# A change to a kernel

A Trainium2 kernel in Tile. Each change is traced through the code before it is run; then its result is given, and at the end why.

## The inputs

From the reference program:

~~~python
D_MODEL = 1024
BATCH = 1
SEQ = 2048
DEPTH = 2
HEAD_DIM = 64
N_Q_HEADS = 8
N_KV_HEADS = 2
Q_PER_KV = N_Q_HEADS // N_KV_HEADS
ATTN_WIDTH = N_Q_HEADS * HEAD_DIM
KV_WIDTH = N_KV_HEADS * HEAD_DIM
WINDOW = 128
ATTN_BLOCK = 128
ROPE_DIM = HEAD_DIM // 4
ROPE_THETA = 500000.0
N_SG_GROUPS = 8
SG_GROUP_DIM = 64
SG_WIDTH = N_SG_GROUPS * SG_GROUP_DIM
SG_CHUNK = 128
EVEN_GATE_WIDTH = ATTN_WIDTH + SG_WIDTH
EVEN_SPLITS = tuple(int(s) for s in np.cumsum([ATTN_WIDTH, KV_WIDTH, KV_WIDTH, SG_WIDTH, SG_WIDTH]))
EVEN_IN_WIDTH = EVEN_SPLITS[-1] + EVEN_GATE_WIDTH
RNN_WIDTH = D_MODEL
RNN_HEADS = 8
RNN_HEAD_DIM = RNN_WIDTH // RNN_HEADS
CONV_WIDTH = 4
CONV_PAD = (2, 1)
RG_LRU_C = 8.0
ODD_IN_WIDTH = 2 * RNN_WIDTH
N_EVEN = (DEPTH + 1) // 2
N_ODD = DEPTH // 2
DEEPNORM_ALPHA = (2 * DEPTH) ** 0.25
DEEPNORM_BETA = (8 * DEPTH) ** -0.25
LN_EPS = 1e-5
NEG_INF = -1e30
kernel_name = "hybrid_swa_gmlp_rglru_deepnorm_encoder"
_first_inputs = setup_inputs
~~~

The reference program's inputs, by name, type and shape:

~~~text
x: float32 [1, 2048, 1024]
c: float32 [1, 1024]
positions: int32 [1, 2048]
ada_w: float32 [2, 1024, 3072]
ada_b: float32 [2, 3072]
ln_g: float32 [2, 1024]
ln_b: float32 [2, 1024]
ev_w_in: float32 [1, 1024, 2816]
ev_w_out: float32 [1, 1024, 1024]
ev_sink: float32 [1, 8]
ev_sg_ln_g: float32 [1, 512]
ev_sg_ln_b: float32 [1, 512]
ev_sg_w: float32 [1, 8, 128, 128]
ev_sg_b: float32 [1, 8, 128]
od_w_in: float32 [1, 1024, 2048]
od_conv_w: float32 [1, 4, 1024]
od_conv_b: float32 [1, 1024]
od_w_a: float32 [1, 2, 8, 128, 128]
od_b_a: float32 [1, 2, 1024]
od_w_x: float32 [1, 2, 8, 128, 128]
od_b_x: float32 [1, 2, 1024]
od_lam: float32 [1, 2, 1024]
od_w_out: float32 [1, 1024, 1024]
~~~

## The kernel

This version passes the check below. Parts that the changes do not touch are left out, as marked.

~~~python
from contextlib import ExitStack
import concourse.bass as bass
import concourse.tile as tile
from concourse import mybir
from concourse._compat import with_exitstack
F32 = mybir.dt.float32
F32R = mybir.dt.float32r
I32 = mybir.dt.int32
AF = mybir.ActivationFunctionType
ALU = mybir.AluOpType
AX = mybir.AxisListType
PSUM = bass.MemoryType.PSUM
DRAM = bass.MemoryType.DRAM
S = 2048
D = 1024
KD = D // 128
C = 512
NT = S // C
ALPHA = 4.0 ** 0.25
EPS = 1e-5
BIG = 8e30
INV_FREQ = (1.0, 0.1939227432012558, 0.03760603070259094, 0.007292664609849453, 0.0014142135623842478,
            0.00027424818836152554, 5.3182957344688475e-05, 1.0313385246263351e-05)
PI = 3.14159265358979323846
PI_CLAMP = 3.1415925
BATCH = 2
NEL = 5
PE_FROM = 14
XH = 1
XB = 2
# ... lines 31 to 72 left out
):
    nc = tc.nc
    act = nc.scalar.activation
    tt = nc.vector.tensor_tensor
    ts = nc.vector.tensor_scalar
    stt = nc.vector.scalar_tensor_tensor
    load = nc.sync.dma_start
    store = nc.sync.dma_start
    xs = x[0]
    left = nc.default_side
    right = "right" if left == "left" else "left"
    def pool(stack, name, side=None, bufs=1, space=None):
        kw = {} if space is None else {"space": space}
        if side is not None:
            kw["side"] = side
        return stack.enter_context(tc.tile_pool(name=name, bufs=bufs, reuse_waits="tile", **kw))
    const = pool(ctx, "const")
    dram = ctx.enter_context(tc.tile_pool(name="scratch", bufs=1, space=DRAM))
    h_d = []
    o_d = []
    for t in range(NT):
        h_d.append([])
        for i in range(2):
            hd = dram.tile([128, KD, C], F32, name=f"h_d{t}_{i}")
            h_d[t].append(hd)
        od = dram.tile([128, 4, C], F32, name=f"o_d{t}")
        o_d.append(od)
    x1_d = dram.tile([S, D], F32, name="x1_d")
    y_d = dram.tile([128, KD, S], F32, name="y_d")
    b_d = dram.tile([128, KD, S], F32, name="b_d")
    wo_d = []
    for i in range(16):
        wd = dram.tile([128, 2, C], F32, name=f"wo_d{i}")
        wo_d.append(wd)
    w_d = []
    for i in range(40):
        wd = dram.tile([128, 2, C], F32, name=f"w_d{i}")
        w_d.append(wd)
    ident = const.tile([128, 128], F32, name="ident")
    ident_r = const.tile([128, 128], F32R, name="ident_r")
    ones = const.tile([128, 128], F32, name="ones")
    nhalf = const.tile([128, 8], F32, name="nhalf")
    cond = const.tile([128, KD], F32, name="cond")
    vcol0 = const.tile([128, 56], F32, name="vcol0")
    vcol1 = const.tile([128, 88], F32, name="vcol1")
    shift = const.tile([128, 2, KD], F32, name="shift")
    scale = const.tile([128, 2, KD], F32, name="scale")
    psp = const.tile([128, 16], F32, name="psp")
    nsp = const.tile([128, 16], F32, name="nsp")
    hbx = const.tile([128, 16], F32, name="hbx")
    carry_f = const.tile([128, KD], F32, name="carry_f")
    halo_x = const.tile([128, KD, 4], F32, name="halo_x")
    halo_g = const.tile([128, KD, 2], F32, name="halo_g")
    first_h = const.tile([128, NT, KD], F32, name="first_h")
    first_a = const.tile([128, NT, KD], F32, name="first_a")
    def rsqrt_eps(dst, src, mul):
        n = dst.shape[-1]
        nc.gpsimd.tensor_scalar(out=dst, in0=src, scalar1=mul, scalar2=EPS, op0=ALU.mult, op1=ALU.add)
        nc.gpsimd.tensor_tensor(out=dst, in0=dst, in1=nhalf[:, 0:n], op=ALU.pow)
    def split(hi, lo, src):
        act(out=hi, in_=src, func=AF.Copy)
        tt(out=lo, in0=src, in1=hi.bitcast(F32), op=ALU.subtract)
    def mm3(ps, ahi, alo, bhi, blo, first, last):
        nc.tensor.matmul(ps, lhsT=ahi, rhs=bhi, start=first, stop=False)
        nc.tensor.matmul(ps, lhsT=ahi, rhs=blo, start=False, stop=False)
        nc.tensor.matmul(ps, lhsT=alo, rhs=bhi, start=False, stop=last)
    def bank(p, tag, shape=(128, C)):
        t = p.tile(list(shape), F32, tag=tag, name=tag)
        return t
    def modulation(mp, pp, tag, layer, part, n, gate=None):
        c0 = part * D + n * C
        acc = mp.tile([128, C], F32, tag="macc", bufs=2, name="macc")
        m = mp.m
        for k2 in range(KD // m):
            aw = mp.tile([128, m, C], F32, tag=tag, name="aw")
            load(out=aw, in_=ada_w[layer, k2 * m * 128:(k2 + 1) * m * 128, c0:c0 + C].rearrange(
                "(j p) n -> p j n", p=128))
            for j in range(m):
                k = m * k2 + j
                if k == 0:
                    ts(out=acc, in0=aw[:, j], scalar1=cond[:, 0:1], scalar2=None, op0=ALU.mult)
                else:
                    stt(out=acc, in0=aw[:, j], scalar=cond[:, k:k + 1], in1=acc, op0=ALU.mult, op1=ALU.add)
        ps = bank(*pp)
        if part == 2:
            brow = mp.tile([1, C], F32, tag="brow", bufs=1, name="brow")
            load(out=brow, in_=ada_b[layer:layer + 1, c0:c0 + C])
            tt(out=acc[0:1, :], in0=acc[0:1, :], in1=brow, op=ALU.add)
            nc.tensor.matmul(ps, lhsT=ones, rhs=acc, start=True, stop=True)
            act(out=gate[:, n * C:n * C + C], in_=ps, func=AF.Copy)
            return
        if layer == 0:
            pr, ks = slice(0, 128), slice(4 * n, 4 * n + 4)
            parts = acc.rearrange("p (k m) -> p k m", k=4)
        else:
            pr, ks = slice(64 * n, 64 * n + 64), slice(0, 8)
            parts = mp.tile([128, 8, 64], F32, tag="parts", bufs=1, name="parts")
            for a in range(2):
                nc.vector.tensor_copy(parts[:, :, 32 * a:32 * a + 32],
                                      acc[:, 256 * a:256 * a + 256].rearrange("p (k q) -> p k q", k=8))
        w = ks.stop - ks.start
        for k in range(w):
            nc.tensor.matmul(ps[pr, k:k + 1], lhsT=parts[:, k], rhs=ones[:, 0:1], start=True, stop=True)
        dst = (shift, scale)[part][pr, layer, ks]
        v0 = layer * 24 + part * 8
        bias = vcol0[pr, v0 + ks.start:v0 + ks.stop]
        if part == 1:
            stt(out=dst, in0=ps[pr, 0:w], scalar=1.0, in1=bias, op0=ALU.add, op1=ALU.add)
        else:
            tt(out=dst, in0=ps[pr, 0:w], in1=bias, op=ALU.add)
# ... lines 183 to 194 left out
    posi = st.tile([16, 128], I32, name="posi")
    load(out=posi, in_=positions.rearrange("o (b p) -> (o b) p", p=128))
    crow = st.tile([8, 128], F32, name="crow")
    load(out=crow, in_=c.rearrange("o (k p) -> (o k) p", p=128))
    nc.gpsimd.memset(ones, 1.0)
    nc.gpsimd.affine_select(out=ident, in_=ones, pattern=[[-1, 128]], compare_op=ALU.is_equal, fill=0.0,
                            base=0, channel_multiplier=1)
    nc.gpsimd.memset(nhalf, -0.5)
    vrow0 = st.tile([56, 128], F32, name="vrow0")
# ... lines 204 to 210 left out
    nsink = ap.tile([128, 8], F32, name="nsink")
# ... lines 212 to 215 left out
    class Ring:
        def __init__(self, p, q, tag, bufs, m):
            self.p, self.q, self.t, self.b, self.m = p, q, tag, bufs, m
        def tile(self, shape, dt, tag=None, bufs=None, name=None):
            if tag == "aw":
                r = self.p.tile(shape, dt, tag=self.t, bufs=self.b, name=name)
            else:
                r = self.q.tile(shape, dt, tag=tag, bufs=1, name=name)
            return r
    cos_t = ap.tile([128, 16, 8], F32, name="cos_t")
    sin_t = ap.tile([128, 16, 8], F32, name="sin_t")
    mask = ap.tile([128, 384], F32, name="mask")
    posf = st.tile([16, 128], F32, name="posf")
    nc.vector.tensor_copy(posf, posi)
    ps = bank(px, "px")
    nc.tensor.transpose(ps[:, 0:16], posf, ident[0:16, 0:16])
    ang = st.tile([128, 16, 8], F32, name="ang")
    for i in range(8):
        ts(out=ang[:, :, i], in0=ps[:, 0:16], scalar1=INV_FREQ[i], scalar2=None, op0=ALU.mult)
    angl = st.tile([128, 16, 8], F32, name="angl")
    turn = st.tile([128, 16, 8], F32, name="turn")
    tmp = st.tile([128, 16, 8], F32, name="tmp")
    nc.gpsimd.memset(angl, 0.0)
    magic = 12582912.0
    for lev in (1 << 20, 1 << 10, 1):
        ts(out=turn, in0=ang, scalar1=1.0 / (2.0 * PI * lev), scalar2=magic, op0=ALU.mult, op1=ALU.add)
        ts(out=turn, in0=turn, scalar1=-magic, scalar2=None, op0=ALU.add)
        for i, piece in enumerate(two_pi_pieces(lev)):
            dst = ang if i < 2 else angl
            stt(out=dst, in0=turn, scalar=-piece, in1=dst, op0=ALU.mult, op1=ALU.add)
    tt(out=ang, in0=ang, in1=angl, op=ALU.add)
    ts(out=turn, in0=ang, scalar1=PI, scalar2=-2.0 * PI, op0=ALU.is_gt, op1=ALU.mult)
    ts(out=tmp, in0=ang, scalar1=-PI, scalar2=2.0 * PI, op0=ALU.is_lt, op1=ALU.mult)
    tt(out=ang, in0=ang, in1=turn, op=ALU.add)
    tt(out=ang, in0=ang, in1=tmp, op=ALU.add)
    ts(out=ang, in0=ang, scalar1=PI_CLAMP, scalar2=-PI_CLAMP, op0=ALU.min, op1=ALU.max)
    act(out=sin_t, in_=ang, func=AF.Sin)
    stt(out=turn, in0=ang, scalar=-1.0, in1=ang, op0=ALU.mult, op1=ALU.max)
    ts(out=turn, in0=turn, scalar1=-1.0, scalar2=PI / 2.0, op0=ALU.mult, op1=ALU.add)
    act(out=cos_t, in_=turn, func=AF.Sin)
# ... lines 256 to 266 left out
    def k_place(n, p):
        if n not in kTs:
            kTs[n] = ap.tile([128, 4, 768], F32R, tag="kT", bufs=2, name="kT")
        return kTs[n][:, :, p * 128:p * 128 + 128]
    vts = {}
    NB = S // 128
# ... lines 273 to 275 left out
    def build(u, part=range(4)):
        t, uu = divmod(u, 2)
        hT = hTs.setdefault(u, ([], []))
        for k2 in part:
            xp = jp.tile([128, 2, 256], F32, tag="xp", bufs=2, name="xp")
            load(out=xp, in_=xs[u * 256:u * 256 + 256, k2 * 256:k2 * 256 + 256].rearrange("(b p) f -> p b f", p=128))
            hi = jp.tile([128, 2, 256], F32R, tag="act", bufs=18, name="hhi")
            lo = jp.tile([128, 2, 256], F32R, tag="act", bufs=18, name="hlo")
# ... lines 284 to 287 left out
            h = jp.tile([128, 2, 256], F32, tag="hm", bufs=2, name="hm")
            for j in range(2):
                k = 2 * k2 + j
                act(out=h[:, j], in_=ps[:, j], func=AF.Identity, scale=scale[:, 0, k:k + 1],
                    bias=shift[:, 0, k:k + 1])
            split(hi, lo, h)
            for j in range(2):
                hT[0].append(hi[:, j])
                hT[1].append(lo[:, j])
            for d, r in zip(h_d[t], (hi, lo)):
                store(out=d[:, 2 * k2:2 * k2 + 2, uu * 256:uu * 256 + 256], in_=r.bitcast(F32))
    def project(blk):
# ... lines 300 to 310 left out
        qk = ap.tile([128, 10, 64], F32, tag="qk", bufs=4, name="qk")
        qkb[blk] = qk
        act(out=qk[:, 8:10, :], in_=pk[:, 0:128].rearrange("p (h d) -> p h d", h=2), func=AF.Copy)
        vt = ap.tile([128, 128], F32, tag="vt", bufs=7, name="vt")
# ... lines 315 to 317 left out
        rot = ap.tile([128, 4, 10, 8], F32, tag="rot", bufs=2, name="rot")
# ... lines 319 to 331 left out
        ks = ap.tile([128, 4, 128], F32R, tag="ks", bufs=2, name="ks")
# ... lines 333 to 335 left out
        tt(out=ks[:, 2:4, :].rearrange("p k (u d) -> p k u d", u=2),
           in0=kf[:, :, None, :].to_broadcast([128, 2, 2, 64]), in1=kd.bitcast(F32), op=ALU.subtract)
# ... lines 338 to 348 left out
    def window(blk):
        lo_b = max(blk - 1, 0)
        return lo_b, min(blk + 2, NB) - lo_b
    def scores(blk):
# ... lines 353 to 355 left out
        W = nb * 128
# ... lines 357 to 360 left out
        qs = ap.tile([128, 8, 128], F32R, tag="qs", bufs=1, name="qs")
        qt = ap.tile([128, 8, 128], F32R, tag="qT", bufs=2, name="qT")
        nm = ap.tile([128, 8], F32, tag="nm", bufs=2, name="nm")
        rs = ap.tile([128, 8], F32, tag="rs", bufs=2, name="rs")
        es = ap.tile([128, 8], F32, tag="es", bufs=2, name="es")
        P = ap.tile([128, 8, 384], F32, tag="P", bufs=3, name="P")
# ... lines 367 to 395 left out
        T = (tail[-1] if tail and blk % 2 else tq).tile([128, 12, 256], F32, tag="T", bufs=1, name="T")
# ... lines 397 to 420 left out
    def values(blk):
# ... lines 422 to 430 left out
        o = ap.tile([128, 4, 128], F32, tag="oq", bufs=1, name="oq")
# ... lines 432 to 437 left out
    def split_w(ks):
        for k in ks:
            raw = st.tile([128, 768], F32, tag="raw", bufs=2, name="raw")
            load(out=raw, in_=ev_w_in[0, k * 128:k * 128 + 128, 0:768])
            split(wqh[:, k], wql[:, k], raw)
    wqh = jp.tile([128, KD, 768], F32R, name="wqh")
    wql = jp.tile([128, KD, 768], F32R, name="wql")
# ... lines 445 to 467 left out
    def act_pair():
        hi = cp.tile([128, 2, C], F32R, tag="act", bufs=12, name="ahi")
        lo = cp.tile([128, 2, C], F32R, tag="act", bufs=12, name="alo")
        return hi, lo
    def load_hT(t):
        hT = ([], [])
        for k2 in range(4):
            hi, lo = act_pair()
            nc.sync.dma_start(out=hi.bitcast(F32), in_=h_d[t][0][:, 2 * k2:2 * k2 + 2, :])
            nc.sync.dma_start(out=lo.bitcast(F32), in_=h_d[t][1][:, 2 * k2:2 * k2 + 2, :])
            for j in range(2):
                hT[0].append(hi[:, j])
                hT[1].append(lo[:, j])
        return hT
    pja = pool(sp, "pja", right, bufs=2, space=PSUM)
    def early_unit(c0, k):
        raw = ap.tile([128, C], F32, tag="qk", bufs=4, name="raw0")
        load(out=raw, in_=ev_w_in[0, k * 128:k * 128 + 128, c0:c0 + C])
        hl = cp.tile([128, 2, C], F32R, tag="hl", bufs=8, name="hl")
        split(hl[:, 0], hl[:, 1], raw)
        return hl
# ... lines 489 to 502 left out
    def after(ins, preds):
        for p in preds:
            tc.add_manual_dep(ins.ins, p.ins.name,
                              mybir.DependencyInfo(mybir.DependencyClass.NoSync, mybir.DependencyReason.DATA),
                              reason="table order")
    def wunit(srcs, perm=False):
        raw = tp.tile([128, C], F32, tag="raw", bufs=3, name="raw")
        for dst, src in srcs(raw):
            r = load(out=dst, in_=src)
        hl = cp.tile([128, 2, C], F32R, tag="hl", bufs=8, name="hl")
# ... lines 513 to 523 left out
    def banks():
        if turn is None:
            return [bank(pj, "pj") for _ in range(4)]
        r = []
        for _ in range(4):
            r.append(bank(*((pja, "pja"), (px, "px"), (pjb, "pjb"))[turn[0] % 6 // 2]))
            turn[0] += 1
        return r
    def job_cm(unit, hT):
        ps = banks()
        for k in range(KD):
            hl = unit(k)
            for i in range(4):
                sl = slice(i * 128, i * 128 + 128)
                mm3(ps[i], hl[:, 0, sl], hl[:, 1, sl], hT[0][k], hT[1][k], k == 0, k == KD - 1)
        return ps
    def job_tm(unit, hT, order=range(KD)):
        ps = banks()
        for i, k in enumerate(order):
            hl = unit(k)
            for b in range(4):
                sl = slice(b * 128, b * 128 + 128)
                mm3(ps[b], hT[0][k][:, sl], hT[1][k][:, sl], hl[:, 0], hl[:, 1], i == 0, i == KD - 1)
        return ps
    def norm_rows(p, z, dst, g_bc, b_bc, parts=1):
        st6 = p.tile([128, 2, 6], F32, tag="st6", bufs=2, name="st6")
        for n in range(2):
            nc.vector.bn_stats(st6[:, n, :], z[:, n * C:n * C + C])
        mv = p.tile([128, 2], F32, tag="mv", bufs=2, name="mv")
        nc.vector.bn_aggr(mv, st6.rearrange("p a b -> p (a b)"))
        rstd = p.tile([128, 1], F32, tag="rstd", bufs=2, name="rstd")
# ... lines 555 to 564 left out
    g_bc = bp.tile([128, D], F32, name="g_bc")
    b_bc = bp.tile([128, D], F32, name="b_bc")
    gate0 = bp.tile([128, D], F32, name="gate0")
    gate1 = bp.tile([128, D], F32, name="gate1")
    gates = (gate0, gate1)
    load(out=g_bc, in_=ln_g[0:1, :].broadcast_to([128, D]))
    load(out=b_bc, in_=ln_b[0:1, :].broadcast_to([128, D]))
    wsT = bp.tile([128, 8, 128], F32, name="wsT")
    bias_sg = bp.tile([128, 4, 128], F32, name="bias_sg")
    for g in range(2):
        wr = bp.tile([128, 4, 128], F32, tag="wsr", bufs=1, name="wsr")
        load(out=wr, in_=ev_sg_w[0, 4 * g:4 * g + 4].rearrange("g p q -> p g q"))
# ... lines 577 to 582 left out
        load(out=bias_sg[64 * u:64 * u + 64], in_=bs[u].broadcast_to([64, 4, 128]))
# ... lines 584 to 587 left out
    for i in range(4):
        stt(out=bias_sg[:, i, :], in0=ps[:, i * 128:i * 128 + 128], scalar=vcol0[:, 52 + i:53 + i],
            in1=bias_sg[:, i, :], op0=ALU.mult, op1=ALU.add)
    def cols(w, c0):
        return lambda k: (lambda raw: [(raw, w[k * 128:k * 128 + 128, c0:c0 + C])])
    def out_rows(w, c0):
        def f(k):
            if k < 4:
                return lambda raw: [(raw[64 * u:64 * u + 64], w[256 * u + 64 * k:256 * u + 64 * k + 64, c0:c0 + C])
                                    for u in range(2)]
            return lambda raw: [(raw, w[k * 128:k * 128 + 128, c0:c0 + C])]
        return f
    w0 = ev_w_in[0]
    w1 = ev_w_out[0]
    def put_y(y, slot, yt, yp):
        split(yp[0][:, slot % 2], yp[1][:, slot % 2], yt)
        y[0][slot] = yp[0][:, slot % 2]
        y[1][slot] = yp[1][:, slot % 2]
    def sgate(t, hT):
# ... lines 607 to 613 left out
        for b in range(4):
            pv = ps[b].rearrange("p (g d) -> p g d", g=8)
            mu = bp.tile([128, 8], F32, tag="mu", bufs=2, name="mu")
# ... lines 617 to 619 left out
            v = bp.tile([128, 8, 64], F32, tag="sv", bufs=5, name="sv")
# ... lines 621 to 623 left out
            sq = bp.tile([128, 8, 64], F32, tag="sq", bufs=2, name="sq")
            act(out=sq, in_=v, func=AF.Square)
            var = bp.tile([128, 8], F32, tag="var", bufs=2, name="var")
            nc.vector.tensor_reduce(out=var, in_=sq, axis=AX.X, op=ALU.add)
            rsqrt_eps(var, var, 1.0 / 64.0)
            tt(out=v, in0=v, in1=var[:, :, None].to_broadcast([128, 8, 64]), op=ALU.mult)
        gu = bp.tile([128, 4, C], F32, tag="gu", bufs=1, name="gu")
# ... lines 631 to 643 left out
        for i in range(4):
# ... lines 645 to 649 left out
            yt = bp.tile([128, 4, 128], F32, tag="yt", bufs=2, name="yt")
            stt(out=yt, in0=ps.rearrange("p (b n) -> p b n", b=4), scalar=vcol0[:, 48 + i:49 + i],
                in1=bias_sg[:, i:i + 1, :].to_broadcast([128, 4, 128]), op0=ALU.mult, op1=ALU.add)
            yt = yt.rearrange("p b n -> p (b n)")
            tt(out=yt, in0=yt, in1=gu[:, i], op=ALU.mult)
            if i % 2 == 0:
                yp = act_pair()
            put_y(y, 4 + i, yt, yp)
        ca = cols(w0, 1792)
        ps = job_cm(lambda k: wunit(ca(k), perm=True), hT)
        for i in range(4):
            o = bp.tile([128, C], F32, tag="o", bufs=2, name="o")
            load(out=o, in_=o_d[t][:, i, :])
            yt = bp.tile([128, C], F32, tag="yt", bufs=2, name="yt2")
            with tc.high_priority():
                act(out=yt, in_=ps[i], func=AF.Silu)
            tt(out=yt, in0=yt, in1=o, op=ALU.mult)
            if i % 2 == 0:
                yp = act_pair()
            put_y(y, i, yt, yp)
        return y
    def project_out(t, y):
        zt = []
        for b in range(4):
            z = bp.tile([128, D], F32, tag="z", bufs=5, name="z")
            load(out=z, in_=xs[t * C + b * 128:t * C + b * 128 + 128, :])
            zt.append(z)
        for n in range(2):
            cw = out_rows(w1, n * C)
            ps = job_tm(lambda k: wunit(cw(k)), y, (4, 5, 6, 7, 0, 1, 2, 3))
            for b in range(4):
                gz = bp.tile([128, C], F32, tag="gz", bufs=2, name="gz")
                with tc.high_priority():
                    tt(out=gz, in0=ps[b], in1=gate0[:, n * C:n * C + C], op=ALU.mult)
                zs = zt[b][:, n * C:n * C + C]
                stt(out=zs, in0=zs, scalar=ALPHA, in1=gz, op0=ALU.mult, op1=ALU.add)
        for b in range(4):
            r = t * C + b * 128
            norm_rows(bp, zt[b], x1_d[r:r + 128, :], g_bc, b_bc)
    def build1(t):
        hT = ([], [])
        for k2 in range(4):
            hi, lo = act_pair()
            if k2 % XH == 0:
                xp = tp.tile([128, 16, 64 * XH], F32, tag="xp", bufs=XB, name="xp")
                for a in range(4):
                    f0 = 256 * a + 64 * k2
                    load(out=xp[32 * a:32 * a + 32],
                         in_=x1_d[t * C:t * C + C, f0:f0 + 64 * XH].rearrange("(c i) f -> i c f", i=32))
            for j in range(2):
                k = 2 * k2 + j
                f0 = 32 * (k % (2 * XH))
                h = tp.tile([128, C], F32, tag="hm", bufs=2, name="hm")
                nc.vector.transpose(out=h.rearrange("p (c i) -> p c i", i=32), in_=xp[:, :, f0:f0 + 32])
                act(out=hi[:, j], in_=h, func=AF.Identity, scale=scale[:, 1, k:k + 1], bias=shift[:, 1, k:k + 1])
                ts(out=h, in0=h, scalar1=scale[:, 1, k:k + 1], scalar2=shift[:, 1, k:k + 1], op0=ALU.mult, op1=ALU.add)
                nc.gpsimd.tensor_tensor(out=lo[:, j], in0=h, in1=hi[:, j].bitcast(F32), op=ALU.subtract)
                hT[0].append(hi[:, j])
                hT[1].append(lo[:, j])
        return hT
    def prepare(i, pred):
        raw = bp.tile([128, C], F32, tag="praw", bufs=2, name="praw")
        hl = bp.tile([128, 2, C], F32R, tag="phl", bufs=2, name="phl")
        if i < 16:
            n, k = divmod(i, KD)
            after(load(out=raw, in_=od_w_out[0, k * 128:k * 128 + 128, n * C:n * C + C]), [pred])
            tt(out=raw, in0=raw, in1=gate1[:, n * C:n * C + C], op=ALU.mult)
            dst = wo_d[i]
        elif i < 48:
            n, k = divmod(i - 16, KD)
            rows = od_w_in[0].rearrange("(a k q) n -> k a q n", a=4, q=32)
            for a in range(4):
                after(load(out=raw[32 * a:32 * a + 32], in_=rows[k, a, :, n * C:n * C + C]), [pred])
            dst = w_d[i - 16]
        else:
            g = i - 48
            v = raw.rearrange("p (e m n) -> p e m n", e=2, m=2)
            after(load(out=v[:, :, 0, :], in_=od_w_a[0, :, g].rearrange("e i j -> i e j")), [pred])
            after(load(out=v[:, :, 1, :], in_=od_w_x[0, :, g].rearrange("e i j -> i e j")), [pred])
            dst = w_d[i - 16]
        split(hl[:, 0], hl[:, 1], raw)
        store(out=dst, in_=hl.bitcast(F32))
    def vectors1():
        vrow1 = bp.tile([88, 128], F32, name="vrow1")
        load(out=vrow1[0:32], in_=od_conv_w.rearrange("o j (k p) -> (o j k) p", p=128))
        load(out=vrow1[32:40], in_=od_conv_b.rearrange("o (k p) -> (o k) p", p=128))
        load(out=vrow1[40:56], in_=od_b_a.rearrange("o e (k p) -> (o e k) p", p=128))
        load(out=vrow1[56:72], in_=od_b_x.rearrange("o e (k p) -> (o e k) p", p=128))
        load(out=vrow1[72:88], in_=od_lam.rearrange("o e (k p) -> (o e k) p", p=128))
        ps = bank(pm, "pm")
        nc.tensor.transpose(ps[:, 0:88], vrow1, ident[0:88, 0:88])
        act(out=vcol1, in_=ps[:, 0:88], func=AF.Copy)
        lam = vcol1[:, 72:88]
        la = bp.tile([128, 16], F32, name="la")
        lb = bp.tile([128, 16], F32, name="lb")
        ly = bp.tile([128, 16], F32, name="ly")
        l2 = bp.tile([128, 16], F32, name="l2")
        ts(out=la, in0=lam, scalar1=-1.0, scalar2=None, op0=ALU.mult)
        tt(out=lb, in0=la, in1=lam, op=ALU.min)
        nc.gpsimd.memset(ly, 2.718281828459045)
        nc.gpsimd.tensor_tensor(out=lb, in0=ly, in1=lb, op=ALU.pow)
        ts(out=ly, in0=lb, scalar1=2.0, scalar2=None, op0=ALU.add)
        nc.vector.reciprocal(ly, ly)
        tt(out=ly, in0=ly, in1=lb, op=ALU.mult)
        tt(out=l2, in0=ly, in1=ly, op=ALU.mult)
# ... lines 755 to 758 left out
        tt(out=lb, in0=lb, in1=ly, op=ALU.mult)
        ts(out=lb, in0=lb, scalar1=2.0, scalar2=None, op0=ALU.mult)
        stt(out=lb, in0=la, scalar=0.0, in1=lb, op0=ALU.max, op1=ALU.add)
        ts(out=psp, in0=lb, scalar1=4.0, scalar2=None, op0=ALU.mult)
        ts(out=nsp, in0=lb, scalar1=-8.0, scalar2=None, op0=ALU.mult)
# ... lines 764 to 766 left out
    for t, (i0, i1) in enumerate(((0, 8), (8, 24), (24, 38), (38, 56))):
        for i in range(i0, i1):
            todo.append((48 * t + 48 * (i - i0 + 1) // (i1 - i0), order[i]))
    for t in range(NT):
        y = sgate(t, hT)
        for m in mods.get(t, []):
            modulation(Ring(bp, bp, "aw", 2, 2), (pm, "pm"), "aw", *m, gate=gates[m[0]])
        hT = load_hT(t + 1) if t + 1 < NT else build1(0)
        project_out(t, y)
        if t == 0:
            vectors1()
    sd.close()
    sp.close()
    turn = None
    pj = pool(sa, "pj1", bufs=5, space=PSUM)
    pm = pool(sa, "pm1", bufs=3, space=PSUM)
    se = ExitStack()
    rp = pool(se, "rnn", right)
    sf = ExitStack()
    fp = pool(sf, "front", left)
    tp = fp
    zero = fp.tile([128, 516], F32, name="zero")
    nc.gpsimd.memset(zero, 0.0)
    nc.gpsimd.memset(halo_x, 0.0)
    nc.gpsimd.memset(halo_g, 0.0)
    WM = 514
    def el(tag, bufs, dt=F32, w=WM):
        t = (rp if tag in ("G", "sg") else fp).tile([128, w], dt, tag=tag, bufs=bufs, name=tag)
        return t
    def el2(tag, bufs):
        t = rp.tile([128, 2, WM], F32, tag=tag, bufs=bufs, name=tag)
        return t
    def unit1(i):
        hl = cp.tile([128, 2, C], F32R, tag="hl", bufs=8, name="hl")
        nc.sync.dma_start(out=hl.bitcast(F32), in_=w_d[i])
        return hl
    def job1(hT, c0):
        return job_cm(lambda k: unit1(c0 // C * KD + k), hT)
    def span(t):
        j0 = 2 if t == 0 else 0
        return j0, (514 if t == NT - 1 else 512) - j0
    def x_job(t, hT, s):
        X = []
        for i, p in enumerate(job1(hT, s * C)):
# ... lines 811 to 814 left out
            nc.gpsimd.tensor_copy(xt[:, 0:4], halo_x[:, g, :])
            if t == NT - 1:
                nc.gpsimd.memset(xt[:, 516:518], 0.0)
            else:
# ... lines 819 to 822 left out
    def g_job(t, hT, s):
        G = []
        for i, p in enumerate(job1(hT, D + s * C)):
            g = 4 * s + i
            gt = el("G", 5)
            src = gt[:, 2:514]
            if t == NT - 1:
                src = p
            else:
                with tc.high_priority():
                    act(out=src, in_=p, func=AF.Copy)
            sg = el("sg", 2, w=C)
            r = act(out=sg, in_=src, func=AF.Tanh, scale=0.5)
            if t < NT - 1:
                after(r, state["last"])
                state["pend"].append(r)
            stt(out=gt[:, 2:514], in0=sg, scalar=1.0, in1=src, op0=ALU.add, op1=ALU.mult)
            nc.gpsimd.tensor_copy(gt[:, 0:2], halo_g[:, g, :])
            if t < NT - 1:
                nc.gpsimd.tensor_copy(halo_g[:, g, :], gt[:, 512:514])
            G.append(gt)
        return G
    def front(t, s, X):
        j0, W = span(t)
        w = slice(j0, j0 + W)
        pieces = [(j0, W)] if W <= C else [(0, 256), (256, W - 256)]
        res = []
        for g0 in range(0, 4, BATCH):
            sig, tab, root = [], state["pend"], []
            state["pend"] = []
            ra, T, ii = {}, {}, {}
            for i in range(g0, g0 + BATCH):
                g = 4 * s + i
# ... lines 856 to 859 left out
                for j in range(1, 4):
                    stt(out=xc[:, w], in0=xt[:, j0 + j:j0 + j + W], scalar=vcol1[:, 8 * j + g:8 * j + g + 1],
                        in1=xc[:, w], op0=ALU.mult, op1=ALU.add)
                xhi = el("xhi", 2, F32R)
                xlo = el("xlo", 2, F32R)
                split(xhi[:, w], xlo[:, w], xc[:, w])
                hl = rp.tile([128, 2, C], F32R, tag="hg", bufs=2, name="hg")
                nc.sync.dma_start(out=hl.bitcast(F32), in_=w_d[32 + g])
                ra[i] = el2("ra", NEL)
                T[i] = el2("T", NEL)
                ii[i] = el2("ii", NEL)
                for e in range(2):
                    q = 8 * e + g
                    for m in range(2):
                        for p0, n in pieces:
                            p = bank(pm, "pm")
                            sl = slice((2 * e + m) * 128, (2 * e + m) * 128 + 128)
                            mm3(p[:, 0:n], hl[:, 0, sl], hl[:, 1, sl], xhi[:, p0:p0 + n], xlo[:, p0:p0 + n], True,
                                True)
                            if m == 0:
                                r = act(out=ra[i][:, e, p0:p0 + n], in_=p[:, 0:n], func=AF.Sigmoid,
                                        bias=vcol1[:, 40 + q:41 + q])
                                after(r, state["last"])
                                sig.append(r)
                            else:
                                r = act(out=ii[i][:, e, p0:p0 + n], in_=p[:, 0:n], func=AF.Tanh, scale=0.5,
                                        bias=hbx[:, q:q + 1])
                                after(r, state["last"])
                                tab.append(r)
                    r = act(out=T[i][:, e, w], in_=ra[i][:, e, w], func=AF.Tanh, scale=psp[:, q:q + 1])
                    tab.append(r)
                stt(out=ii[i][:, :, w], in0=ii[i][:, :, w], scalar=1.0,
                    in1=xc[:, None, w].to_broadcast([128, 2, W]), op0=ALU.add, op1=ALU.mult)
            for i in range(g0, g0 + BATCH):
                for e in range(2):
                    q = 8 * e + 4 * s + i
                    r = act(out=ra[i][:, e, w], in_=ra[i][:, e, w], func=AF.Exp, scale=nsp[:, q:q + 1])
                    after(r, sig)
                    tab.append(r)
            for i in range(g0, g0 + BATCH):
                g = 4 * s + i
                tw, bw = T[i][:, :, w], ii[i][:, :, w]
                r = act(out=tw, in_=tw, func=AF.Sqrt, scale=0.25)
                after(r, tab)
                root.append(r)
                stt(out=tw, in0=ra[i][:, :, w], scalar=1.0, in1=tw, op0=ALU.add, op1=ALU.mult)
                tt(out=bw, in0=bw, in1=tw, op=ALU.mult)
                for e in range(2):
                    t_, a_, b_ = T[i][:, e, w], ra[i][:, e, w], ii[i][:, e, w]
                    if e == 0:
                        nc.vector.tensor_tensor_scan(out=t_, data0=a_, data1=b_,
                                                     initial=0.0 if t == 0 else carry_f[:, g:g + 1], op0=ALU.mult,
                                                     op1=ALU.add)
                        if t < NT - 1:
                            nc.gpsimd.tensor_copy(carry_f[:, g:g + 1], T[i][:, 0, j0 + W - 1:j0 + W])
                    else:
                        nc.vector.tensor_tensor_scan(out=t_[:, ::-1], data0=a_[:, ::-1], data1=b_[:, ::-1],
                                                     initial=0.0, op0=ALU.mult, op1=ALU.add)
                        eng = nc.gpsimd if t < NT - 1 else nc.vector
                        eng.tensor_copy(first_h[:, t, g:g + 1], T[i][:, 1, j0:j0 + 1])
                        if t < NT - 1:
                            nc.vector.tensor_tensor_scan(out=b_[:, ::-1], data0=a_[:, ::-1],
                                                         data1=zero[:, w][:, ::-1], initial=1.0, op0=ALU.mult,
                                                         op1=ALU.add)
                            nc.gpsimd.tensor_copy(first_a[:, t, g:g + 1], ii[i][:, 1, j0:j0 + 1])
                nc.gpsimd.tensor_tensor(out=T[i][:, 0, w], in0=T[i][:, 0, w], in1=T[i][:, 1, w], op=ALU.add)
                res.append((T[i][:, 0], ii[i][:, 1]))
            state["last"] = root
        return res
    y3 = ([], [])
    def back(t, s, res, G):
        j0, W = span(t)
        w = slice(j0, j0 + W)
        tok = slice(t * C - 2 + j0, t * C - 2 + j0 + W)
        for i in range(4):
            g = 4 * s + i
            y, A = res[i]
            stt(out=y[:, w], in0=y[:, w], scalar=0.5, in1=G[i][:, w], op0=ALU.mult, op1=ALU.mult)
            if t == NT - 1:
                store(out=y_d[:, g, t * C - 2:t * C], in_=y[:, 0:2])
                if i % 2 == 0:
                    yp = act_pair()
                split(yp[0][:, i % 2], yp[1][:, i % 2], y[:, 2:514])
                y3[0].append(yp[0][:, i % 2])
                y3[1].append(yp[1][:, i % 2])
            else:
                store(out=y_d[:, g, tok], in_=y[:, w])
                stt(out=A[:, w], in0=A[:, w], scalar=0.5, in1=G[i][:, w], op0=ALU.mult, op1=ALU.mult)
                store(out=b_d[:, g, tok], in_=A[:, w])
    for t in range(NT):
        if t < NT - 1:
            for s in range(2):
                X = x_job(t, hT, s)
                if s == 1:
                    nxt = build1(t + 1)
                f = front(t, s, X)
                back(t, s, f, g_job(t, hT, s))
            hT = nxt
        else:
            X0 = x_job(t, hT, 0)
            f0 = front(t, 0, X0)
            X1 = x_job(t, hT, 1)
            f1 = front(t, 1, X1)
            sf.close()
            back(t, 0, f0, g_job(t, hT, 0))
            G1 = g_job(t, hT, 1)
    def unit_out(i):
        hl = cp.tile([128, 2, C], F32R, tag="hl", bufs=8, name="hl")
        nc.sync.dma_start(out=hl.bitcast(F32), in_=wo_d[i])
        return hl
    def part_out(ps, hl, k):
        for b in range(4):
            sl = slice(b * 128, b * 128 + 128)
            mm3(ps[b], y3[0][k][:, sl], y3[1][k][:, sl], hl[:, 0], hl[:, 1], k == 0, k == KD - 1)
    ps3 = [banks(), [bank(pj, "pj")] + [bank(pm, "pm") for _ in range(3)]]
    for n in range(2):
        for k in range(4):
            part_out(ps3[n], unit_out(n * KD + k), k)
    wo = [[None] * KD, [None] * KD]
    def resident(p, n, k):
        w = p.tile([128, 2, C], F32R, name=f"wo{n}_{k}")
        nc.sync.dma_start(out=w.bitcast(F32), in_=wo_d[n * KD + k])
        wo[n][k] = w
    oq = pool(ctx, "outq", left)
    cr = oq.tile([128, NT, KD], F32, name="cr")
    for t in range(NT - 2, -1, -1):
        if t == NT - 2:
            nc.vector.tensor_copy(cr[:, t], first_h[:, t + 1])
        else:
            tt(out=cr[:, t], in0=first_a[:, t + 1], in1=cr[:, t + 1], op=ALU.mult)
            tt(out=cr[:, t], in0=cr[:, t], in1=first_h[:, t + 1], op=ALU.add)
    def load_y(t):
        if t == NT - 1:
            return y3
        y = ([], [])
        for k2 in range(4):
            yt = oq.tile([128, 2, C], F32, tag="yt", bufs=2, name="yt")
            load(out=yt, in_=y_d[:, 2 * k2:2 * k2 + 2, t * C:t * C + C])
            bt = oq.tile([128, 2, C], F32, tag="bt", bufs=2, name="bt")
            n = C if t < NT - 2 else C - 2
            load(out=bt[:, :, 0:n], in_=b_d[:, 2 * k2:2 * k2 + 2, t * C:t * C + n])
            for j in range(2):
                k = 2 * k2 + j
                for u, c0, c1 in ((t, 0, C - 2), (t + 1, C - 2, C)):
                    if u < NT - 1:
                        stt(out=yt[:, j, c0:c1], in0=bt[:, j, c0:c1], scalar=cr[:, u, k:k + 1],
                            in1=yt[:, j, c0:c1], op0=ALU.mult, op1=ALU.add)
            hi, lo = act_pair()
            split(hi, lo, yt)
            for j in range(2):
                y[0].append(hi[:, j])
                y[1].append(lo[:, j])
        return y
    def residual_tile(t, b):
        r = t * C + b * 128
        z = oq.tile([128, D], F32, tag="z", bufs=4, name="z")
        load(out=z, in_=x1_d[r:r + 128, :])
        return z
    zt = [residual_tile(NT - 1, b) for b in range(4)]
    for k in range(1):
        resident(oq, 0, k)
    back(NT - 1, 1, f1, G1)
    y2 = load_y(NT - 2)
    for n in range(2):
        for k in range(4, KD):
            part_out(ps3[n], unit_out(n * KD + k), k)
    se.close()
    op = pool(ctx, "outp", right)
    g_bc = op.tile([128, D], F32, name="g_bc1")
    b_bc = op.tile([128, D], F32, name="b_bc1")
    load(out=g_bc, in_=ln_g[1:2, :].broadcast_to([128, D]))
    load(out=b_bc, in_=ln_b[1:2, :].broadcast_to([128, D]))
    def finish(t, b, z):
        r = t * C + b * 128
        norm_rows(op, z, out[0, r:r + 128, :], g_bc, b_bc, 2 if t == 0 and b == 3 else 1)
    for n in range(2):
        cs = slice(n * C, n * C + C)
        for b in range(4):
            stt(out=zt[b][:, cs], in0=zt[b][:, cs], scalar=ALPHA, in1=ps3[n][b], op0=ALU.mult, op1=ALU.add)
    for b in range(4):
        finish(NT - 1, b, zt[b])
    for n in range(2):
        for k in range(KD):
            if wo[n][k] is None:
                resident(op, n, k)
    cnt = 0
    zt = [residual_tile(NT - 2, b) for b in range(4)]
    for n in range(2):
        cs = slice(n * C, n * C + C)
        ps = banks() if n == 0 else [bank(pj, "pj")] + [bank(pm, "pm") for _ in range(3)]
        for k in range(KD):
            for b in range(4):
                sl = slice(b * 128, b * 128 + 128)
                mm3(ps[b], y2[0][k][:, sl], y2[1][k][:, sl], wo[n][k][:, 0], wo[n][k][:, 1], k == 0, k == KD - 1)
        for b in range(4):
            stt(out=zt[b][:, cs], in0=zt[b][:, cs], scalar=ALPHA, in1=ps[b], op0=ALU.mult, op1=ALU.add)
            if n == 1:
                finish(NT - 2, b, zt[b])
    for t in range(NT - 3, -1, -1):
        y = load_y(t)
        for b0, n in ((0, 0), (0, 1), (2, 0), (2, 1)):
            for b in (b0, b0 + 1):
                if n == 0:
                    zt[b] = residual_tile(t, b)
                z = zt[b]
                sl = slice(b * 128, b * 128 + 128)
                ps = bank(pj, "pj") if cnt % 8 < 5 else bank(pm, "pm")
                cnt += 1
                cs = slice(n * C, n * C + C)
                for k in range(KD):
                    mm3(ps, y[0][k][:, sl], y[1][k][:, sl], wo[n][k][:, 0], wo[n][k][:, 1], k == 0, k == KD - 1)
                stt(out=z[:, cs], in0=z[:, cs], scalar=ALPHA, in1=ps, op0=ALU.mult, op1=ALU.add)
                if n == 1:
                    finish(t, b, z)
_INS = ["x", "c", "positions", "ada_w", "ada_b", "ln_g", "ln_b", "ev_w_in", "ev_w_out", "ev_sink", "ev_sg_ln_g",
        "ev_sg_ln_b", "ev_sg_w", "ev_sg_b", "od_w_in", "od_conv_w", "od_conv_b", "od_w_a", "od_b_a", "od_w_x",
        "od_b_x", "od_lam", "od_w_out"]
_OUTS = [((1, 2048, 1024), "float32")]
def kernel(**inputs):
# ... lines 1079 to 1085 left out
    for name in _INS:
        a = _np.ascontiguousarray(inputs[name])
        arrays[f"in_{name}_dram"] = a
        args.append(nc.dram_tensor(f"in_{name}_dram", a.shape, _mybir.dt.from_np(a.dtype), kind="ExternalInput").ap())
    for i, (shape, dtype) in enumerate(_OUTS):
        dt = _mybir.dt.from_np(_np.dtype(dtype))
        args.append(nc.dram_tensor(f"out_{i}_dram", shape, dt, kind="ExternalOutput").ap())
# ... lines 1093 to 1098 left out
~~~

## The check

Each version is built for the chip and then run in the instruction-level simulator with its race detector on. The run must end, and the outputs must be finite and agree with the reference within bounds. A version can fail by a data race, a semaphore race, a deadlock, NaN or inf, wrong values, a read of memory that it has not written, or a refusal by the build. The simulator fills memory that was never written with NaN and refuses most reads of bytes that still belong to an earlier tile. Tile gives a tile its slot at its first write; tiles of one tag take their slots in the order in which the code first writes them, while other ready work may be reordered; a deadlock over slots is found when the kernel is built.

## Change 1, to the kernel above

~~~diff
--- before.py
+++ after.py
@@ -98,8 +98,11 @@
         od = dram.tile([128, 4, C], F32, name=f"o_d{t}")
         o_d.append(od)
     x1_d = dram.tile([S, D], F32, name="x1_d")
-    y_d = dram.tile([128, KD, S], F32, name="y_d")
+    y_d = dram.tile([128, KD, 2], F32, name="y_d")
+    a_d = dram.tile([128, KD, S], F32, name="a_d")
     b_d = dram.tile([128, KD, S], F32, name="b_d")
+    f_d = dram.tile([128, KD, S], F32, name="f_d")
+    g_d = dram.tile([128, KD, S], F32, name="g_d")
     wo_d = []
     for i in range(16):
         wd = dram.tile([128, 2, C], F32, name=f"wo_d{i}")
@@ -123,8 +126,7 @@
     carry_f = const.tile([128, KD], F32, name="carry_f")
     halo_x = const.tile([128, KD, 4], F32, name="halo_x")
     halo_g = const.tile([128, KD, 2], F32, name="halo_g")
-    first_h = const.tile([128, NT, KD], F32, name="first_h")
-    first_a = const.tile([128, NT, KD], F32, name="first_a")
+    carry_b = const.tile([128, NT, KD], F32, name="carry_b")
     def rsqrt_eps(dst, src, mul):
         n = dst.shape[-1]
         nc.gpsimd.tensor_scalar(out=dst, in0=src, scalar1=mul, scalar2=EPS, op0=ALU.mult, op1=ALU.add)
@@ -785,8 +787,6 @@
     sf = ExitStack()
     fp = pool(sf, "front", left)
     tp = fp
-    zero = fp.tile([128, 516], F32, name="zero")
-    nc.gpsimd.memset(zero, 0.0)
     nc.gpsimd.memset(halo_x, 0.0)
     nc.gpsimd.memset(halo_g, 0.0)
     WM = 514
@@ -904,26 +904,23 @@
                 root.append(r)
                 stt(out=tw, in0=ra[i][:, :, w], scalar=1.0, in1=tw, op0=ALU.add, op1=ALU.mult)
                 tt(out=bw, in0=bw, in1=tw, op=ALU.mult)
-                for e in range(2):
-                    t_, a_, b_ = T[i][:, e, w], ra[i][:, e, w], ii[i][:, e, w]
-                    if e == 0:
-                        nc.vector.tensor_tensor_scan(out=t_, data0=a_, data1=b_,
-                                                     initial=0.0 if t == 0 else carry_f[:, g:g + 1], op0=ALU.mult,
-                                                     op1=ALU.add)
-                        if t < NT - 1:
-                            nc.gpsimd.tensor_copy(carry_f[:, g:g + 1], T[i][:, 0, j0 + W - 1:j0 + W])
-                    else:
-                        nc.vector.tensor_tensor_scan(out=t_[:, ::-1], data0=a_[:, ::-1], data1=b_[:, ::-1],
-                                                     initial=0.0, op0=ALU.mult, op1=ALU.add)
-                        eng = nc.gpsimd if t < NT - 1 else nc.vector
-                        eng.tensor_copy(first_h[:, t, g:g + 1], T[i][:, 1, j0:j0 + 1])
-                        if t < NT - 1:
-                            nc.vector.tensor_tensor_scan(out=b_[:, ::-1], data0=a_[:, ::-1],
-                                                         data1=zero[:, w][:, ::-1], initial=1.0, op0=ALU.mult,
-                                                         op1=ALU.add)
-                            nc.gpsimd.tensor_copy(first_a[:, t, g:g + 1], ii[i][:, 1, j0:j0 + 1])
+                t_, a_, b_ = T[i][:, 0, w], ra[i][:, 0, w], ii[i][:, 0, w]
+                nc.vector.tensor_tensor_scan(out=t_, data0=a_, data1=b_,
+                                             initial=0.0 if t == 0 else carry_f[:, g:g + 1], op0=ALU.mult,
+                                             op1=ALU.add)
+                if t < NT - 1:
+                    nc.gpsimd.tensor_copy(carry_f[:, g:g + 1], T[i][:, 0, j0 + W - 1:j0 + W])
+                    tok = slice(t * C - 2 + j0, t * C - 2 + j0 + W)
+                    store(out=a_d[:, g, tok], in_=ra[i][:, 1, w])
+                    store(out=b_d[:, g, tok], in_=ii[i][:, 1, w])
+                    store(out=f_d[:, g, tok], in_=t_)
+                    continue
+                t_, a_, b_ = T[i][:, 1, w], ra[i][:, 1, w], ii[i][:, 1, w]
+                nc.vector.tensor_tensor_scan(out=t_[:, ::-1], data0=a_[:, ::-1], data1=b_[:, ::-1],
+                                             initial=0.0, op0=ALU.mult, op1=ALU.add)
+                nc.vector.tensor_copy(carry_b[:, t, g:g + 1], T[i][:, 1, j0:j0 + 1])
                 nc.gpsimd.tensor_tensor(out=T[i][:, 0, w], in0=T[i][:, 0, w], in1=T[i][:, 1, w], op=ALU.add)
-                res.append((T[i][:, 0], ii[i][:, 1]))
+                res.append(T[i][:, 0])
             state["last"] = root
         return res
     y3 = ([], [])
@@ -933,19 +930,17 @@
         tok = slice(t * C - 2 + j0, t * C - 2 + j0 + W)
         for i in range(4):
             g = 4 * s + i
-            y, A = res[i]
+            if t < NT - 1:
+                store(out=g_d[:, g, tok], in_=G[i][:, w])
+                continue
+            y = res[i]
             stt(out=y[:, w], in0=y[:, w], scalar=0.5, in1=G[i][:, w], op0=ALU.mult, op1=ALU.mult)
-            if t == NT - 1:
-                store(out=y_d[:, g, t * C - 2:t * C], in_=y[:, 0:2])
-                if i % 2 == 0:
-                    yp = act_pair()
-                split(yp[0][:, i % 2], yp[1][:, i % 2], y[:, 2:514])
-                y3[0].append(yp[0][:, i % 2])
-                y3[1].append(yp[1][:, i % 2])
-            else:
-                store(out=y_d[:, g, tok], in_=y[:, w])
-                stt(out=A[:, w], in0=A[:, w], scalar=0.5, in1=G[i][:, w], op0=ALU.mult, op1=ALU.mult)
-                store(out=b_d[:, g, tok], in_=A[:, w])
+            store(out=y_d[:, g, :], in_=y[:, 0:2])
+            if i % 2 == 0:
+                yp = act_pair()
+            split(yp[0][:, i % 2], yp[1][:, i % 2], y[:, 2:514])
+            y3[0].append(yp[0][:, i % 2])
+            y3[1].append(yp[1][:, i % 2])
     for t in range(NT):
         if t < NT - 1:
             for s in range(2):
@@ -981,31 +976,30 @@
         nc.sync.dma_start(out=w.bitcast(F32), in_=wo_d[n * KD + k])
         wo[n][k] = w
     oq = pool(ctx, "outq", left)
-    cr = oq.tile([128, NT, KD], F32, name="cr")
-    for t in range(NT - 2, -1, -1):
-        if t == NT - 2:
-            nc.vector.tensor_copy(cr[:, t], first_h[:, t + 1])
-        else:
-            tt(out=cr[:, t], in0=first_a[:, t + 1], in1=cr[:, t + 1], op=ALU.mult)
-            tt(out=cr[:, t], in0=cr[:, t], in1=first_h[:, t + 1], op=ALU.add)
     def load_y(t):
-        if t == NT - 1:
-            return y3
         y = ([], [])
+        n = C if t < NT - 2 else C - 2
         for k2 in range(4):
-            yt = oq.tile([128, 2, C], F32, tag="yt", bufs=2, name="yt")
-            load(out=yt, in_=y_d[:, 2 * k2:2 * k2 + 2, t * C:t * C + C])
-            bt = oq.tile([128, 2, C], F32, tag="bt", bufs=2, name="bt")
-            n = C if t < NT - 2 else C - 2
-            load(out=bt[:, :, 0:n], in_=b_d[:, 2 * k2:2 * k2 + 2, t * C:t * C + n])
+            ks = slice(2 * k2, 2 * k2 + 2)
+            parts = []
+            for tag, src in (("at", a_d), ("bt", b_d), ("ft", f_d), ("gt", g_d)):
+                p = oq.tile([128, 2, C], F32, tag=tag, bufs=2, name=tag)
+                load(out=p[:, :, 0:n], in_=src[:, ks, t * C:t * C + n])
+                parts.append(p)
+            at, bt, ft, gt = parts
             for j in range(2):
                 k = 2 * k2 + j
-                for u, c0, c1 in ((t, 0, C - 2), (t + 1, C - 2, C)):
-                    if u < NT - 1:
-                        stt(out=yt[:, j, c0:c1], in0=bt[:, j, c0:c1], scalar=cr[:, u, k:k + 1],
-                            in1=yt[:, j, c0:c1], op0=ALU.mult, op1=ALU.add)
+                h = bt[:, j, 0:n]
+                nc.vector.tensor_tensor_scan(out=h[:, ::-1], data0=at[:, j, 0:n][:, ::-1], data1=h[:, ::-1],
+                                             initial=carry_b[:, t + 1, k:k + 1], op0=ALU.mult, op1=ALU.add)
+                if t > 0:
+                    nc.gpsimd.tensor_copy(carry_b[:, t, k:k + 1], bt[:, j, 0:1])
+            nc.gpsimd.tensor_tensor(out=ft[:, :, 0:n], in0=ft[:, :, 0:n], in1=bt[:, :, 0:n], op=ALU.add)
+            stt(out=ft[:, :, 0:n], in0=ft[:, :, 0:n], scalar=0.5, in1=gt[:, :, 0:n], op0=ALU.mult, op1=ALU.mult)
+            if n < C:
+                load(out=ft[:, :, n:C], in_=y_d[:, ks, :])
             hi, lo = act_pair()
-            split(hi, lo, yt)
+            split(hi, lo, ft)
             for j in range(2):
                 y[0].append(hi[:, j])
                 y[1].append(lo[:, j])
~~~

### Trace

1. The diff, hunk by hunk.
 - DRAM: `y_d` shrinks to [128, KD, 2]; `a_d`, `f_d`, `g_d` are new at [128, KD, S].
 - const: `first_h` and `first_a` go; `carry_b` [128, NT, KD] comes.
 - front pool: `zero` and its memset go.
 - `front`: for t < 3 the backward scans go, and three stores (`ra`, `ii`, forward scan) come, then `continue`. For t = 3 `carry_b[:, 3]` is written, and `res` holds one AP per entry.
 - `back`: for t < 3 only G is stored; for t = 3 the old path remains with a two-column `y_d`.
 - `outq`: `cr` goes; tag `yt` is replaced by `at`, `ft`, `gt` beside `bt`, all [128, 2, C] with bufs=2; the backward scan, add and gating move into `load_y`.

2. Token ranges. `span` gives t=0: j0=2, W=510, tokens 0..509; t=1: 510..1021; t=2: 1022..1533; t=3: W=514, tokens 1534..2047. So `tok` covers 0..1533 in `a_d`, `b_d`, `f_d`, `g_d` without overlap. `load_y(2)` reads 1024..1533 (n=510), `load_y(1)` 512..1023, `load_y(0)` 0..511. Every token read has been stored under the same name. Columns 510..511 of `ft` at t=2 come from `y_d[:, ks, :]`, tokens 1534 and 1535, stored for all eight g by `back(3, 0, ...)` and `back(3, 1, f1, G1)`, both written ahead of `y2 = load_y(NT - 2)`. No unwritten read here.

3. Carries. Does each scan start from the right state? `carry_b[:, 3]` takes column j0=0 of the backward scan at t=3, h at token 1534. `load_y(2)` starts at token 1533 with `carry_b[:, t + 1]` = index 3, and writes index 2 from token 1024. `load_y(1)` starts at 1023 with index 2; `load_y(0)` starts at 511 with index 1. The chain is exact.

4. Arithmetic. The old result was 0.5·(f + h_local)·G plus 0.5·A·G times the carry. The new one is 0.5·(f + h)·G with h already carrying the state. The two are equal. The last two columns of `ft` at t=2 are loaded after gating of columns 0:n only, and `y_d` holds gated values, so nothing is gated twice.

5. In-place scan: `out=h[:, ::-1]`, `data1=h[:, ::-1]` name the same bytes in the same order. Can an output overwrite an unread input? The Trainium skill says the half-splitting two-port modes serve single-source ops; this has two SBUF tensor inputs, fp32, so one ascending stream reads element i before writing it. Both inputs span all 128 partitions, so their start quadrants agree. The Pool add and copy use SBUF operands only, and the loads and stores move fp32 to fp32, so no cast on SP.

6. Slots in `front`. The three new stores read `ra`, `ii`, `T` tiles (bufs 5); a later tile of the tag waits on those DMAs, which wait only on earlier work. The `continue` is in the loop over i, so `state["last"] = root` still runs per batch. `res` is empty for t < 3 and `back` leaves before `res[i]`. For t = 3 batches append in i order. G tiles (bufs 5) are released by the `g_d` store before the next `g_job` needs four. No cycle.

7. Slots in `load_y`. `y3` holds eight `act` tiles of 12; the earlier `part_out` calls for k in 0..3 on both banks groups free four, so `y2` finds eight, unchanged. Each `at`/`bt`/`ft`/`gt` pair is freed by its own iteration's operations. No wait reaches forward.

8. Space. `oq` opens after `sf.close()` but before `se.close()`, and `back(NT - 1, 1, f1, G1)`, the `zt` tiles, `resident(oq, 0, 0)` and `load_y(NT - 2)` all come before `se.close()`. So `oq` coexists with `rp`, `cp` and `const`. Bytes per partition, from printed lines, without padding:
 - `rp`: G 5·2056 = 10,280; sg 2·2048 = 4,096; hg 2·4,096 = 8,192; ra, T, ii 3·5·4,112 = 61,680. Sum 84,248.
 - `cp`: act 12·4,096 = 49,152; hl 8·4,096 = 32,768. Sum 81,920. `cp` is live: `unit_out` and `act_pair` use it here.
 - `const` after the change: 512·3 + 32 + 32 + 224 + 352 + 64 + 64 + 64·3 + 32 + 128 + 64 + 128 = 2,848.
 - `oq` before: cr 128, yt 8,192, bt 8,192, z 4·4,096 = 16,384, one resident 4,096. Sum 36,992.
 - `oq` after: four tags of 8,192 = 32,768, z 16,384, resident 4,096. Sum 53,248.

9. Totals. Before, const was 2,976 (`first_h` and `first_a` at 128 each against `carry_b` 128): 84,248 + 81,920 + 2,976 + 36,992 = 206,136. After: 84,248 + 81,920 + 2,848 + 53,248 = 222,264. The Trainium skill puts the usable partition at about 208 KiB, 224 KiB less 16 KiB of descriptor scratch: about 212,992 bytes. The old total leaves about 6,800; the new one exceeds it by about 9,272. Padding or a left-out tag only adds.

10. Could the overlap be avoided? All six kinds of `oq` tile have their first use in code before `se.close()`, and `rp` is an open pool when `oq` is entered, so its bytes are not on offer to `oq`. The freed `zero` (2,064 bytes) was in the front pool, already closed and not counted. If the build granted the whole 224 KiB, 229,376, the sum would fit; that would need the scratch not to be reserved, and the left-out lines of `kernel` do not show this. The single resident weight in `oq`, with 15 deferred to `op`, fits a tight budget.

11. Weighing. Data flow, carries, gating and slot order close in steps 2 to 7, so no wrong value, race or hang is expected. The doubled staging in `oq` beside the still open `rnn` pool is the one fault, and it is met while space is given out, before any run. The forecast is a refusal by the build for lack of SBUF space; the remaining doubt is the exact limit.

Verdict before the run: the build refuses it (chance of passing: 17 in 100).

### Result

The version was refused by the build.

~~~text
ValueError: Not enough space for pool "outq" with 52 kb per partition, max_allocated=0 in MemoryType.SB. There was 42.4375 kb per partition left
  Pool allocated at kernel.py:88
  line 1088, in kernel: kernel_body(tc, *args)
~~~

## Trying a fix

Steps 8 to 10 found this fault. The message's 52 kb for `outq` is step 8's 53,248 bytes; the 42.4375 kb left is 43,456, so 9,792 are missing. One buffer for each of the four `load_y` tags frees 16,384; halving only two frees 8,192, too little.

~~~diff
--- before.py
+++ after.py
@@ -984,5 +984,5 @@
             parts = []
             for tag, src in (("at", a_d), ("bt", b_d), ("ft", f_d), ("gt", g_d)):
-                p = oq.tile([128, 2, C], F32, tag=tag, bufs=2, name=tag)
+                p = oq.tile([128, 2, C], F32, tag=tag, bufs=1, name=tag)
                 load(out=p[:, :, 0:n], in_=src[:, ks, t * C:t * C + n])
                 parts.append(p)
~~~

`outq` falls to 16,384 + 16,384 + 4,096 = 36,864 bytes, or 36 kb, below the space left and below the old pool's 36,992, so `outp` should fit too. Each staging tile is released by the scan, add, gating or split of its own `k2`, none of which needs a later staging tile; no slot cycle is expected. The remaining risk is a hidden fault in the in-place reversed scan or the new DRAM traffic. Chance of passing: 89 in 100.

The patched version passed the check.

The build now grants `outq` its 36 kb, and the run ends with values that agree with the reference; the patched version was not run on a chip. The in-place reversed scan and the new DRAM traffic, left open in the forecast, passed with it. The patch cures the shortage for the check and keeps the change whole. It gives up double buffering: a tag's next load waits for the last use of its tile in the previous `k2`.

## Why change 1 failed

The deciding rule is that a pool must fit in the bytes left beside the pools still open when it is entered; it comes from the build's message. Before the change, `load_y` staged through two tags, `yt` and `bt`, so the same pool order with `rp` still open needed 36,992 bytes and fitted. The change doubled the tags and left that order alone.

On a chip. The build refuses this version, so no program exists and nothing reaches a chip.

The trace in hindsight. The forecast was right. Steps 8 and 9 decided it: the pool sum is exact, and the live pools named are the right ones. The computed excess of 9,272 against the 9,792 that the message implies differs by 520 bytes.

Step 5 is false in "one ascending stream": `out`, `data0` and `data1` are all taken with `[:, ::-1]`, so the addresses descend; its finding that element i is read before it is written still stands, and the values of the patched version agree with it.

Step 10's doubt, a grant of all 229,376 bytes, is settled: beside 169,016 that would have left 60,360, against 43,456 reported.

To carry over. When a change makes a pool larger, by more tags, more buffers or larger tiles, add up bufs times tile bytes for every tag of that pool, and set the sum beside the pools still open when it is entered.
